# A change to a kernel

A Trainium2 kernel in raw Bass. Each change is traced through the code before it is run; then its result is given, and at the end why.

## The inputs

From the reference program:

~~~python
D_MODEL = 1024
BATCH = 1
SEQ = 256
DEPTH = 2
GRID_W = 64
CTX_LEN = 256
HEAD_DIM = 64
N_Q_HEADS = 8
N_KV_HEADS = 2
Q_PER_KV = N_Q_HEADS // N_KV_HEADS
ATTN_WIDTH = N_Q_HEADS * HEAD_DIM
KV_WIDTH = N_KV_HEADS * HEAD_DIM
N_FOURIER_GROUPS = 8
FOURIER_GROUP_DIM = 64
FOURIER_WIDTH = N_FOURIER_GROUPS * FOURIER_GROUP_DIM
MIX_WIDTH = ATTN_WIDTH + FOURIER_WIDTH
IN_WIDTH = ATTN_WIDTH + 2 * KV_WIDTH + FOURIER_WIDTH
WINDOW = 128
BLOCK = 128
FFN_HIDDEN = -(-8 * D_MODEL // (3 * 256)) * 256
ROPE_THETA = 10000.0
ROPE_PAIRS_PER_AXIS = HEAD_DIM // 4
RMS_EPS = 1e-6
N_MOD = 6
NEG_INF = -1e30
CHUNK = 64
D_RWKV = D_MODEL // 2
RWKV_HEAD = 64
RWKV_HEADS = D_RWKV // RWKV_HEAD
LORA_W = 64
LORA_A = 64
LORA_V = 32
LORA_G = 160
RWKV_GN_EPS = 64e-5
D_MLSTM = D_MODEL // 2
MLSTM_HEADS = 4
MLSTM_HEAD = D_MLSTM // MLSTM_HEADS
CONV_W = 4
MLSTM_NORM_EPS = 1e-5
D_FF = ((8 * D_MODEL // 3 + 255) // 256) * 256
NORM_EPS = 1e-6
HALF = 0.5
N_GATE = 2 * D_MODEL
def setup_inputs(seed=0):
    out = dict(first_inputs(seed))
    for name, value in second_inputs(seed + 1).items():
        if name != "x":
            out[name + "_2"] = value
    return out
def setup_inputs(seed=0):
    import zlib
    import numpy as np
    out = dict(_drawn_inputs(seed))
    spreads = {}
    factors = {'sink': 8.0,
     'rw_w_up_2': 4.106,
     'rw_a0_2': 3.311,
     'rw_k_k_2': 4.796,
     'rw_k_a_2': 2.863,
     'rw_gn_w_2': 3.502,
     'rw_gn_b_2': 7.171,
     'vres_bias_2': 62.32,
     'ml_conv_b_2': 8.0,
     'ml_i_bias_2': 64.0,
     'ml_norm_w_2': 3.248,
     'vres_down_2': 8.0,
     'vres_up_2': 8.0,
     'ffn2_norm_2': 3.263}
    for name, (base, spread) in spreads.items():
        noise = np.random.default_rng([zlib.crc32(name.encode()), seed]).standard_normal(out[name].shape)
        drawn = base * np.exp(spread * noise) if base else spread * noise
        out[name] = __import__('jax').numpy.asarray(drawn.astype(out[name].dtype))
    for name, factor in factors.items():
        out[name] = (out[name] * factor).astype(out[name].dtype)
    return out
~~~

## The kernel

This version passes the check below. Parts that the changes do not touch are left out, as marked.

~~~python
from contextlib import ExitStack
import numpy as np
import concourse.bass as bass
from concourse import mybir
F32 = mybir.dt.float32
F32R = mybir.dt.float32r
ALU = mybir.AluOpType
ACT = mybir.ActivationFunctionType
AX_X = mybir.AxisListType.X
P = 128
D = 1024
T = 256
KD = D // P
# ... lines 14 to 17 left out
HD = 64
QT = 4
CHUNK = 64
NC_ = T // CHUNK
UNITS = QT * NC_
RMS_EPS, GN_EPS, ML_EPS = 1e-6, 64e-5, 1e-5
R0, K0, V0, XWA, XG, MISC, MQ, MK, MO, MV, GATES = 0, 4, 8, 12, 13, 14, 15, 19, 23, 27, 31
ZT = MV
NT2 = GATES + 2 * KD
# ... lines 27 to 54 left out
LEVELS = [2, 4, 8, 16, 32]
C2, C2_N = spans([("ident", P), ("twice", P), ("fold", 2), ("ones", P), ("headones", P), ("headsum", QT * 8), ("headrow", QT * P),
                  ("restart", T), ("strict", CHUNK), ("incl", CHUNK), ("low1", CHUNK), ("up1", CHUNK),
                  ("eye", CHUNK)] + [(f"lev{m}", CHUNK) for m in LEVELS]
# ... lines 59 to 70 left out
def constants():
# ... lines 72 to 92 left out
    c1 = dict(cos=np.cos(ang).T[pair], sin=np.sin(ang).T[pair], rot=rot, dft=dft, chc=chc, chs=-chs,
# ... lines 94 to 114 left out
        for which in range(2):
            fold[strip * STRIP + which, which] = 1.0
    c2 = dict(ident=np.eye(P), twice=2.0 * np.eye(P), fold=fold, ones=np.ones((P, P)), headones=two, headsum=headsum.reshape(P, -1),
# ... lines 118 to 122 left out
              one=np.ones((P, 1)), **{f"lev{m}": block(m) for m in LEVELS}, **{"self": self_})
# ... lines 124 to 131 left out
def program(nc, wa, wd, c1_in, c2_in, vec_in, small_in, four_in, x_in, ctx_in, out):
    with ExitStack() as ctx:
# ... lines 134 to 140 left out
        nsq = sb("nsq", KD, T)
# ... lines 142 to 144 left out
        sg = sb("sg", 2, T)
        hid = sb("hid", 2, T)
# ... lines 147 to 157 left out
        with nc.sbuf_tensor("work", [P, WORK], F32) as work:
# ... lines 159 to 163 left out
        ps = ctx.enter_context(nc.psum_tensor("ps", [P, 8, 512], F32))
# ... lines 165 to 197 left out
        shared = top[0]
        raw = place(5, 2 * T)
        u_tok = place(4, 512)
        top[0] = max(top[0], shared + KD * 2 * T)
        mix = work[:, shared:shared + KD * 2 * T].rearrange("p (a b) -> p a b", b=2 * T)
        c1 = place(C1_N)
        wfour = place(LAYERS * QT, P)
        def const1(name):
            return c1[:, C1[name][0]:C1[name][1]]
        top[0] = 0
        S_ = [place(QT, T) for _ in range(12)]
        lw, aa, vg, gg, bon, lcum, e1, e2, e0, kk, bb, tmp = S_
        slot0 = top[0]
        diff = work[:, slot0:slot0 + 15 * T].rearrange("p (a b) -> p a b", b=T)
        at_, art, ws, aoff = (place(QT, T) for _ in range(4))
# ... lines 213 to 219 stand in the diff
        state = place(2, QT, HD)
        sdec = place(QT, HD)
        kt, bh, kh, khc, bhc = kk, bb, e0, lw, aa
        khc_t, bhc_t, v_t = vg, lcum, e2
        xs, xt = tmp, khc
        rr, nu, yy, yq = ws, aoff, at_, xs
# ... lines 226 to 232 stand in the diff
        row_m, row_f, row_g = (rows4[:, i, :] for i in range(3))
        ya, yb = gg, bhc
        inv_norm = tmp[0:8, 3, :]
        umix = work[:, 6 * QT * T:8 * QT * T].rearrange("p (a b) -> p a b", b=T)
        a_loaded = [sem("a_loaded0"), sem("a_loaded1")]
        d_loaded = [sem("d_loaded0"), sem("d_loaded1")]
        a_used, d_used = sem("a_used"), sem("d_used")
        early_loaded = [sem(f"early_loaded{i}") for i in range(ADA_EARLY)]
        in_loaded, vec_loaded, c2_loaded, const_loaded, small_loaded, out_stored = (
            sem(n) for n in ("in_loaded", "vec_loaded", "c2_loaded", "const_loaded", "small_loaded", "out_stored"))
        cs_zero, cs_ready, ada_early, ada_row, ada_turned, ada_free, gain_ready = (
            sem(n) for n in ("cs_zero", "cs_ready", "ada_early", "ada_row", "ada_turned", "ada_free", "gain_ready"))
        onto_scaled, onto_part = sem("onto_scaled"), sem("onto_part")
        norm_sq, norm_sum, norm_part, norm_tok, norm_rt, norm_rstd, norm_all, norm_scaled, norm_out = (
            sem(n) for n in ("norm_sq", "norm_sum", "norm_part", "norm_tok", "norm_rt", "norm_rstd", "norm_all",
# ... lines 248 to 265 left out
        mh_arg, mh_s, mh_em, mh_nd, mh_am, mh_pm, mh_ee, mh_ems, mh_dn, mh_abs, mh_rc, mh_h = (
            sem(f"mh_{n}") for n in ("arg", "s", "em", "nd", "am", "pm", "ee", "ems", "dn", "abs", "rc", "h"))
        t_hi_ready, t_half, t_even, t_done, t_free = (
            sem(n) for n in ("t_hi_ready", "t_half", "t_even", "t_done", "t_free"))
# ... lines 270 to 313 left out
        def ada_stage(name):
            return (f"ada{name}", A_ADA + ada_from[name], dict(ada_parts)[name], None)
# ... lines 316 to 340 left out
            return range(first, first + each[w]) if w <= PAIRS else []
        def ada_chunk(g):
            name = [m for m, _ in ada_parts if ada_from[m] <= g][-1]
            return chunk0[f"ada{name}"] + g - ada_from[name]
        def early_chunk(g):
            n = g - ada_from["early"]
            return n if 0 <= n < ADA_EARLY else None
        def fill(name):
            return range(ada_from[name], ada_from[name] + ADA_FILL)
        def wait(eng, semaphore, value, i=None, step=2):
            if i is not None:
                eng.wait_ge(semaphore, i * step + value)
            elif value > 0:
                eng.wait_ge(semaphore, value)
        def norm_bank(key):
            return 6 + n_id[key] % 2
# ... lines 357 to 369 stand in the diff
            return lambda k: mod[:, l * NMOD + part * KD + k, which:which + 1]
        def gain_of(l, i, which):
            return lambda k: gain[:, l, i, k, which:which + 1]
        def token_cols(l, which):
            return slice(which * T, which * T + T)
        block = ctx.enter_context(nc.Block())
        @block.sync
        def _(sp):
            def load_a(c, slot, src, wait=True):
                if wait:
                    sp.wait_ge(a_used, c - 1)
                sp.dma_start(ring_a[:, slot].rearrange("p a b c -> p (a b c)"), src).then_inc(a_loaded[slot], 16)
            def load_d(d, slot, src, wait=True):
                if wait:
                    sp.wait_ge(d_used, d - 1)
                sp.dma_start(ring_d[:, slot].rearrange("p a b -> p (a b)"), src).then_inc(d_loaded[slot], 16)
# ... lines 386 to 421 left out
            sp.dma_start(out, nsq[:, :, :]).then_inc(out_stored, 16)
            sp.wait_ge(out_stored, 16)
        @block.gpsimd
        def _(pool):
            def rest_h(key):
                sid = split_id[key]
                for k in range(KD):
                    pool.wait_ge(hh_ready, sid * KD + k + 1)
                    nc.gpsimd.tensor_tensor(h_lo[:, k, :], nsq[:, k, :], h_hi[:, k, :].bitcast(F32), ALU.subtract)\
# ... lines 431 to 436 left out
            for l in range(LAYERS):
# ... lines 438 to 440 left out
                def rest_t(t, i=None):
                    n, c = l * NT2 + t, chunk0[f"proj2{l}"] + t // 2
# ... lines 443 to 450 left out
                pool.wait_ge(t_even, l * ((NT2 - 1) // 2) + (T_VECTOR - 1) // 2 + 1)
                with pool.Fori(0, (NT2 - T_VECTOR) // 4) as i:
                    for u in range(4):
                        rest_t(T_VECTOR + u, i)
                for t in range(NT2 - (NT2 - T_VECTOR) % 4, NT2):
# ... lines 456 to 458 left out
        def _(act):
# ... lines 460 to 467 left out
            def norm(key, src, call=None, ready=None, onto=None, first=None, also=None, summed=None):
# ... lines 469 to 474 left out
                for i in range(PIECES):
# ... lines 476 to 482 left out
                    if summed is None:
                        nc.scalar.activation(nsq[:, k, :], src[:, k, :], ACT.Square).then_inc(norm_sq, 1)
# ... lines 485 to 489 left out
                    nc.scalar.activation(nsq[:, k, :], ps[:, i, :].rearrange("p (a t) -> p a t", t=T), ACT.Square,
                                         scale=0.5).then_inc(norm_sq, 1)
# ... lines 492 to 494 left out
                nc.scalar.copy(nrt[:, :], ps[:, norm_bank(key), 0:T]).then_inc(norm_part, 1)
# ... lines 496 to 498 left out
                nc.scalar.activation(nst[:, 0:2], ps[:, norm_bank(key), T:T + 2], ACT.Sqrt, bias=const("eps_rms"),
                                     scale=1.0 / D).then_inc(norm_rt, 1)
            def round_a(call, f, i=None):
# ... lines 502 to 505 left out
                for part in range(2):
                    nc.scalar.copy(w_hi[:, f % 2, part], ring_a[:, c % 2, part]).then_inc(hi_a, 1)
            def round_d(call, f, i=None):
# ... lines 509 to 512 left out
                nc.scalar.copy(d_hi[:, f % 2], ring_d[:, d % 2]).then_inc(hi_d, 1)
            def round_h(sid, modulated=None):
                for k in range(KD):
                    act.wait_ge(v_ready, sid * KD + k + 1)
                    if modulated is None:
                        nc.scalar.copy(h_hi[:, k, :], nsq[:, k, :]).then_inc(hh_ready, 1)
                    else:
                        gains, shift = modulated
                        nc.scalar.activation(nsq[:, k, :], hn[:, k, :], ACT.Identity, scale=gains(k), bias=shift(k))
                        nc.scalar.activation(h_hi[:, k, :], hn[:, k, :], ACT.Identity, scale=gains(k), bias=shift(k))\
                            .then_inc(hh_ready, 1)
            def ffn(call):
                round_a(call, 1)
                round_d(call, 0)
                def tile(f, i=None):
                    t = call * FT + f
                    wait(act, gu_done, t + 1, i)
                    wait(act, hid_mul, t - 1, i)
                    nc.scalar.activation(sg[:, f % 2, :], ps[:, 4 + f % 2, 0:T], ACT.Silu).then_inc(sg_ready, 1)
                    if f + 2 < FT:
                        round_a(call, f + 2, i)
                    if f + 1 < FT:
                        round_d(call, f + 1, i)
# ... lines 536 to 547 left out
            def empty(stage, i, dst, cols=slice(0, T)):
# ... lines 549 to 552 left out
                nc.scalar.copy(dst, src).then_inc(proj_free, 1)
            def fourier(call, l, which):
                for j in range(QT):
                    act.wait_ge(fo_dft, call * QT + j + 1)
                    nc.scalar.copy(fu[:, j, :], ps[:, j, :]).then_inc(fo_fu, 1)
                for j in range(QT):
                    act.wait_ge(fo_ch, call * QT + j + 1)
                    nc.scalar.copy(fm[:, j, :], ps[:, j, 0:T]).then_inc(fo_fm, 1)
                for j in range(QT):
                    act.wait_ge(fo_w, call * QT + j + 1)
                    nc.scalar.copy(mixin[:, QT + j, token_cols(l, which)], ps[:, j, T:2 * T]).then_inc(fo_out, 1)
            def attention(call, l, which):
                n_keys = 2 * T if which == 0 else T
                def exps(w, kv):
# ... lines 567 to 570 left out
                    nc.scalar.activation(probs[:, kv, 0:n_keys], ps[:, kv, 0:n_keys], ACT.Exp, scale=HD ** -0.5,
                                         bias=tiny[:, kv, 1:2], accum_out=tiny[:, kv, 2:3]).then_inc(at_exp, 1)
                def sinks(w, kv):
                    h = kv * 4 + w % 4
                    nc.scalar.activation(tiny[:, kv, 3:4], vcol("sink", l * 8 + h), ACT.Exp,
                                         bias=tiny[:, kv, 1:2]).then_inc(at_snk, 1)
                def turned(w, kv):
# ... lines 578 to 581 left out
                    nc.scalar.copy(pt[:, u % 2, 0:n_keys // P, :],
                                   ps[:, 2 + u % 2, 0:n_keys].rearrange("p (a b) -> p a b", b=P)).then_inc(at_pt, 1)
                def out_pair(w):
                    blk, j = w // 4, w % 4
                    act.wait_ge(at_pv, call * 16 + 2 * w + 2)
                    nc.scalar.copy(mixin[:, j, which * T + blk * P:which * T + (blk + 1) * P],
# ... lines 588 to 601 left out
            def ada(g):
# ... lines 603 to 607 left out
                nc.scalar.copy(ada_rows[:, u, :], ps[:, 4 + u, 0:T]).then_inc(ada_row, 1)
# ... lines 609 to 619 left out
            for l in range(LAYERS):
# ... lines 621 to 633 left out
                bank = 4 + tile0[stage] % 2
                nc.scalar.copy(raw[:, 0, 0:T], ps[:, bank, 0:T])
                nc.scalar.copy(kall[:, T:2 * T], ps[:, bank, T:2 * T]).then_inc(proj_free, 1)
# ... lines 637 to 661 left out
            for l in range(LAYERS):
# ... lines 663 to 667 left out
                def round_t(t, i=None):
                    n, c = l * NT2 + t, c0 + t // 2
                    if t % 2 == 0:
                        wait(act, a_loaded[c % 2], 16 * (c // 2 + 1), i, 16)
                    wait(act, t_done, n - 1, i, 4)
                    nc.scalar.copy(t_hi[:, t % 2], ring_a[:, c % 2, t % 2]).then_inc(t_hi_ready, 1)
                norm(("mix", l, 0), x[:, :, :], first=lambda: round_t(0), summed=3 + 2 * l)
                round_h(split_id[("mix", l, 0)])
                round_t(1)
# ... lines 677 to 680 left out
                def empty_t(t, i=None):
                    wait(act, t_done, l * NT2 + t + 1, i, 4)
                    to = z[:, t, 1:T + 1] if i is None else z[:, bass.ds(i * 4 + t, 1), 1:T + 1]
                    src = ps[:, 4 + t % 2, 0:T]
                    nc.scalar.activation(to, src if i is None else src.rearrange("p (a b) -> p a b", a=1), ACT.Copy)\
                        .then_inc(t_free, 1)
                    round_t(t + 2, i)
                def empty_values(t):
                    act.wait_ge(t_done, l * NT2 + t + 2)
                    both = ps[:, 5 if t == MV else 7, :].rearrange("p (b s n) -> p s b n", b=2, s=2)
                    for u in range(2):
                        j = t + u - MV
                        nc.scalar.copy(mv[:, :, j * P:(j + 1) * P], both[:, (t + u) % 2]).then_inc(t_free, 1)
                    round_t(t + 2)
                    round_t(t + 3)
                def empty_gate(t):
                    g = t - GATES
                    act.wait_ge(t_done, l * NT2 + t + 1)
                    nc.scalar.activation((gate_a if g < KD else gate_b)[:, g % KD, :], ps[:, gate_bank(t), 0:T], ACT.Sigmoid)\
                        .then_inc(t_free, 1)
                    if t + 2 < NT2:
                        round_t(t + 2)
# ... lines 703 to 710 left out
                nc.scalar.activation(tmp[:, 1, :], z[:, XG, 1:T + 1], ACT.Sigmoid)
                nc.scalar.activation(tmp[0:32, 2, :], z[0:32, MISC, 1:T + 1], ACT.Sigmoid).then_inc(rw_a, 1)
                empty_t(16)
                act.wait_ge(rw_p, RP.at("lw", l))
                for j in range(QT):
                    ins = nc.scalar.activation(lw[:, j, :], ps[:, j // 2, j % 2 * T:j % 2 * T + T], ACT.Sigmoid,
# ... lines 717 to 719 left out
                for j in range(QT):
                    ins = nc.scalar.activation(aa[:, j, :], ps[:, 2 + j // 2, j % 2 * T:j % 2 * T + T], ACT.Sigmoid,
# ... lines 722 to 725 left out
                nc.scalar.copy(gg, ps[:, 6:8, :].rearrange("p a (b t) -> p (a b) t", t=T)).then_inc(rw_a, 1)
                for t in range(18, 24):
                    empty_t(t)
                if l:
                    act.wait_ge(vres_p, 1)
                    for j in range(QT):
                        ins = nc.scalar.activation(vg[:, j, :], ps[:, j // 2, j % 2 * T:j % 2 * T + T], ACT.Sigmoid,
# ... lines 733 to 739 left out
                nc.scalar.activation(e0, e0, ACT.Exp).then_inc(rw_a, 1)
                nc.scalar.activation(e1, lcum, ACT.Exp).then_inc(rw_a, 1)
                nc.scalar.activation(e2, lcum, ACT.Exp, scale=-1.0).then_inc(rw_a, 1)
                def to_tokens(dst, banks):
                    src = ps[:, banks:banks + 2, :].rearrange("p b (u c) -> p (b u) c", c=P)
                    d = units(dst).rearrange("p (u o) c -> p u o c", o=2)
                    for odd in range(2):
                        for h in range(2):
                            ins = nc.scalar.copy(d[h * 64:h * 64 + 64, :, odd, :],
                                                 src[odd * 64:odd * 64 + 64, :, h * 64:h * 64 + 64])
                    return ins
                empty_values(MV)
                act.wait_ge(rw_p, RP.at("vt", l))
                act.wait_ge(rw_v, RV.at("kh", l))
                to_tokens(v_t, 2).then_inc(rw_a, 1)
                act.wait_ge(rw_p, RP.at("khct", l))
                to_tokens(khc_t, 0).then_inc(rw_a, 1)
                act.wait_ge(rw_p, RP.at("bhct", l))
                to_tokens(bhc_t, 4).then_inc(rw_a, 1)
                act.wait_ge(ml_p, MP.at("if", l))
                nc.scalar.activation(row_m, ps[0:4, 6, T:2 * T], ACT.Abs, bias=vcol(f"fb{l}", 0)[0:4]).then_inc(ml_a, 1)
                act.wait_ge(ml_a, MA.at("ab", l))
                nc.scalar.activation(row_m, row_m, ACT.Exp, scale=-1.0).then_inc(ml_a, 1)
                act.wait_ge(ml_a, MA.at("ex", l))
                nc.scalar.activation(row_m, row_m, ACT.Ln, bias=const("one")[0:4]).then_inc(ml_a, 1)
# ... lines 765 to 781 stand in the diff
                empty_gate(gates_at("mean", 1)[0])
                act.wait_ge(ml_p, MP.at("var", l))
                nc.scalar.activation(yb, ps[:, 2:4, :].rearrange("p a (b t) -> p (a b) t", t=T), ACT.Sqrt,
                                     bias=const("eps_ml"), scale=1.0 / P).then_inc(ml_a, 1)
                nc.scalar.activation(z[:, MO:MO + QT, 1:T + 1], z[:, MO:MO + QT, 1:T + 1], ACT.Sigmoid)\
                    .then_inc(ml_a, 1)
                for i in range(len(LEVELS)):
                    step = l * len(LEVELS) + i
                    for half in range(2):
                        act.wait_ge(lev_p, LP.at(f"w{half}", step))
                        nc.scalar.copy(units(ws)[:, half * 8:half * 8 + 8, :],
                                       ps[:, half, :].rearrange("p (u t) -> p u t", t=CHUNK)).then_inc(lev_a, 1)
                    for t in gates_at("level", i):
                        empty_gate(t)
                for c in range(NC_):
                    step = l * NC_ + c
                    act.wait_ge(ch_p, CP.at("r", step))
                    nc.scalar.copy(rr[:, :, c * CHUNK:(c + 1) * CHUNK],
                                   ps[:, 0, 0:QT * HD].rearrange("p (j v) -> p j v", v=HD)).then_inc(ch_a, 1)
                    for t in gates_at("chunk", c):
                        empty_gate(t)
                empty_gate(gates_at("y", 0)[0])
                act.wait_ge(rw_v, RV.at("s2", l))
                nc.scalar.activation(small_y[:, 4, :], small_y[:, 3, :], ACT.Sqrt, bias=const("eps_gn"),
                                     scale=1.0 / HD).then_inc(rw_a, 1)
                act.wait_ge(rw_p, RP.at("yT", l))
                src = ps[0:64, 0:4, :].rearrange("p b (u c) -> p (b u) c", c=P)
                for h in range(2):
                    ins = nc.scalar.copy(units(tmp)[h * 64:h * 64 + 64, :, :], src[:, :, h * 64:h * 64 + 64])
                ins.then_inc(rw_a, 1)
                empty_gate(gates_at("y", 1)[0])
# ... lines 813 to 818 left out
        def _(dve):
# ... lines 820 to 828 left out
            def ada(g, i=None):
# ... lines 830 to 833 left out
                nc.vector.tensor_tensor(
                    mod[:, to, :], ps[:, 4 + u, T:T + 4].rearrange("p (a b) -> p a b", b=2),
                    vec[:, bias][:, :, None].to_broadcast([P, 2, 2]), ALU.add).then_inc(ada_free, 1)
            def gains(done, chunks, which):
                dve.wait_ge(ada_free, chunks)
                parts = [(1, "pre_mix", 1.0), (2, "post_mix", 0.0), (4, "pre_ffn", 1.0), (5, "post_ffn", 0.0)]
                for l, i in which:
                    part, name, plus = parts[i]
                    v0, v1 = V[f"{name}{l}"]
                    ins = nc.vector.scalar_tensor_tensor(
                        gain[:, l, i], mod[:, l * NMOD + part * KD:l * NMOD + (part + 1) * KD, :], plus,
                        vec[:, v0:v1][:, :, None].to_broadcast([P, KD, 2]), ALU.add, ALU.mult)
                ins.then_inc(gain_ready, 1)
                dve.wait_ge(gain_ready, done)
            def norm(key, src, gains, dst, shifted=False, onto=None, also=None):
# ... lines 849 to 856 left out
                def scale(k):
                    return nc.vector.scalar_tensor_tensor(dst[:, k, :], src[:, k, :], gains(k), rstd_of(key),
                                                          ALU.mult, ALU.mult)
                if onto is not None:
                    m, step = onto_id[key], KD // PIECES
                    for i in range(PIECES + 1):
                        if i < PIECES:
                            for k in range(i * step, (i + 1) * step):
                                ins = scale(k)
# ... lines 866 to 872 left out
                for k in range(KD):
                    ins = scale(k)
# ... lines 875 to 891 left out
            def norm_split(key, src, call=None, gains=None):
# ... lines 893 to 898 left out
                for k in range(KD):
                    if gains is None:
                        ins = nc.vector.tensor_tensor(hn[:, k, :], src[:, k, :], rstd_of(key), ALU.mult)
                    else:
                        ins = nc.vector.scalar_tensor_tensor(nsq[:, k, :], src[:, k, :], gains(k), rstd_of(key),
                                                             ALU.mult, ALU.mult)
                    ins.then_inc(v_ready, 1)
            def ffn(call):
                rest_a(call, 1)
                rest_d(call, 0)
                def tile(f, i=None):
                    t = call * FT + f
                    wait(dve, sg_ready, t + 1, i)
                    nc.vector.tensor_tensor(hid[:, f % 2, :], sg[:, f % 2, :], ps[:, 4 + f % 2, T:2 * T], ALU.mult)\
                        .then_inc(hid_mul, 1)
                    wait(dve, hid_mul, t + 1, i)
                    wait(dve, dn_done, t - 1, i)
                    nc.vector.tensor_copy(hid_hi[:, f % 2, :], hid[:, f % 2, :]).then_inc(hid_rounded, 1)
                    wait(dve, hid_rounded, t + 1, i)
                    nc.vector.tensor_tensor(hid_lo[:, f % 2, :], hid[:, f % 2, :], hid_hi[:, f % 2, :].bitcast(F32),
                                            ALU.subtract).then_inc(hid_ready, 1)
                    if f + 2 < FT:
                        rest_a(call, f + 2, i)
                    if f + 1 < FT:
                        rest_d(call, f + 1, i)
# ... lines 924 to 976 left out
            for l in range(LAYERS):
# ... lines 978 to 993 left out
                cos, sin = (const1(n)[:, None, :].to_broadcast([P, 5, T]) for n in ("cos", "sin"))
# ... lines 995 to 1041 left out
            def wide(bank):
                return ps[:, bank:bank + 2, :].rearrange("p a (b t) -> p (a b) t", t=T)
            dve.wait_ge(norm_out, n_id[("post_ffn", 1, 0)] + 1)
            for l in range(LAYERS):
# ... lines 1046 to 1048 left out
                p0 = l * NT2
# ... lines 1050 to 1061 left out
                for t in range(MIXED):
                    rows = slice(0, P) if t != MISC else slice(0, 32)
                    zz = z[rows, t, 1:T + 1]
                    dve.wait_ge(t_free, p0 + t + 1)
# ... lines 1066 to 1129 left out
                pc = units(e1)[:, :, CHUNK - 1:CHUNK].to_broadcast([P, UNITS, CHUNK])
                nc.vector.tensor_tensor(units(khc), units(kh), pc, ALU.mult).then_inc(rw_v, 1)
                nc.vector.tensor_tensor(units(bhc), units(bh), pc, ALU.mult).then_inc(rw_v, 1)
                dve.wait_ge(t_free, p0 + MK + QT)
                for tap in range(4):
                    if tap:
                        dve.wait_ge(ml_v, MVS.at(f"c{tap - 1}", l))
                    for k in range(2 * QT):
                        zz = z[:, MQ + k, 1:T + 1 - tap]
                        if tap == 0:
                            ins = nc.vector.tensor_scalar(nsq[:, k, :], zz, vcol(f"tap3{l}", k),
                                                          vcol(f"conv_b{l}", k), ALU.mult, ALU.add)
                        else:
                            ins = nc.vector.scalar_tensor_tensor(nsq[:, k, tap:T], zz, vcol(f"tap{3 - tap}{l}", k),
                                                                 nsq[:, k, tap:T], ALU.mult, ALU.add)
# ... lines 1145 to 1149 left out
                nc.vector.tensor_scalar(row_f, ps[0:4, 6, T:2 * T], vcol(f"fb{l}", 0)[0:4], 0.0, ALU.add, ALU.min)\
                    .then_inc(ml_v, 1)
                m("mn")
                nc.vector.tensor_tensor(row_g, row_f, row_m, ALU.subtract).then_inc(ml_v, 1)
                m("lf")
                ones_row = const("one")[0:4].to_broadcast([4, T])
                nc.vector.tensor_tensor_scan(row_f, ones_row, row_g, 0.0, ALU.mult, ALU.add).then_inc(ml_v, 1)
                m("F")
                nc.vector.scalar_tensor_tensor(row_g, ps[0:4, 6, 0:T], vcol(f"ib{l}", 0)[0:4], row_f,
                                               ALU.add, ALU.subtract).then_inc(ml_v, 1)
                m("g")
                nc.vector.tensor_tensor_scan(row_m, ones_row, row_g, 0.0, ALU.mult, ALU.max).then_inc(ml_v, 1)
                m("M")
                nc.vector.tensor_tensor(row_f, row_f, row_m, ALU.add).then_inc(ml_v, 1)
                m("fm")
                nc.vector.tensor_scalar(row_m, row_m, -1.0, None, ALU.mult).then_inc(ml_v, 1)
                def masked(dst, bank, mask):
                    return nc.vector.tensor_tensor(
                        dst.rearrange("p j (c t) -> p j c t", t=CHUNK),
                        ps[:, bank:bank + 2, :].rearrange("p b (j c t) -> p (b j) c t", c=NC_, t=CHUNK),
                        const(mask)[:, None, None, :].to_broadcast([P, QT, NC_, CHUNK]), ALU.mult)
                def next_level(i):
                    nc.vector.tensor_tensor(
                        units(aoff), units(at_), const(f"lev{LEVELS[i]}")[:, None, :].to_broadcast([P, UNITS, CHUNK]),
                        ALU.mult).then_inc(lev_g, 1)
                eye = const("eye")[:, None, :].to_broadcast([P, UNITS, CHUNK])
# ... lines 1176 to 1180 left out
                nc.vector.tensor_tensor(units(xt), units(at_),
                                        const("up1")[:, None, :].to_broadcast([P, UNITS, CHUNK]), ALU.mult)\
# ... lines 1183 to 1190 left out
                dve.wait_ge(rw_p, RP.at("art", l))
                masked(art, 4, "incl").then_inc(rw_v, 1)
                for h in range(5):
                    r = l * 4 + h
                    if h < 4:
                        dve.wait_ge(mh_arg, r + 1)
                        if r >= 2:
                            dve.wait_ge(mh_ee, r - 1)
                        nc.vector.tensor_tensor(am[:, h % 2, :], ps[:, h % 2, 0:T + P], const("tri"), ALU.add)\
                            .then_inc(mh_am, 1)
                        dve.wait_ge(mh_ee, r + 1)
                        dve.wait_ge(mh_s, r + 1)
                        if r >= 2:
                            dve.wait_ge(mh_nd, r - 1)
                        nc.vector.scalar_tensor_tensor(pm[:, h % 2, :], ps[:, 2 + h % 2, 0:T + P], float(P) ** -0.5,
# ... lines 1206 to 1214 stand in the diff
                            .then_inc(mh_abs, 1)
                        dve.wait_ge(mh_abs, r + 1)
                        nc.vector.reciprocal(dn[:, o, :], dn[:, o, :]).then_inc(mh_rc, 1)
                        dve.wait_ge(mh_rc, r + 1)
                        nc.vector.tensor_tensor(hN[:, h - 1, :], ps[:, 6 + o, 0:T], dn[:, o, :], ALU.mult)\
                            .then_inc(mh_h, 1)
                dve.wait_ge(ml_p, MP.at("mu", l))
                nc.vector.scalar_tensor_tensor(hc, wide(0), -1.0 / P, hN, ALU.mult, ALU.add).then_inc(ml_v, 1)
                next_level(0)
                def standardise(j):
                    nc.vector.reciprocal(yb[:, j, :], yb[:, j, :]).then_inc(ml_v, 1)
                    m(f"rec{j}")
                    nc.vector.tensor_tensor(hc[:, j, :], hc[:, j, :], yb[:, j, :], ALU.mult).then_inc(ml_v, 1)
                    m(f"hs{j}")
                    nc.vector.scalar_tensor_tensor(yb[:, j, :], hc[:, j, :], vcol(f"ml_w{l}", j),
                                                   z[:, MO + j, 1:T + 1], ALU.mult, ALU.mult).then_inc(ml_v, 1)
                for i in range(len(LEVELS)):
                    step = l * len(LEVELS) + i
                    if i + 1 < len(LEVELS):
                        dve.wait_ge(lev_p, LP.at("w1", step))
                        next_level(i + 1)
                    for half in range(2):
                        us = slice(half * 8, half * 8 + 8)
                        dve.wait_ge(lev_p, LP.at(f"x{half}", step))
                        for buf, bank in ((xs, 2), (xt, 4))[i == len(LEVELS) - 1:]:
                            ins = nc.vector.tensor_tensor(
                                units(buf)[:, us, :], units(buf)[:, us, :],
                                ps[:, bank + half, :].rearrange("p (u t) -> p u t", t=CHUNK), ALU.subtract)
# ... lines 1243 to 1248 left out
                for c in range(NC_):
                    step = l * NC_ + c
                    if c == 0:
                        nc.vector.memset(state[:, 0], 0.0).then_inc(ch_v, 1)
                    elif c < NC_ - 1:
                        dve.wait_ge(ch_v, CV.at("s", step - 1))
                        nc.vector.tensor_tensor(
                            sdec, state[:, c % 2],
                            e1[:, :, c * CHUNK + CHUNK - 1:c * CHUNK + CHUNK].to_broadcast([P, QT, HD]),
                            ALU.mult).then_inc(ch_v, 1)
                    dve.wait_ge(ch_p, CP.at("u", step))
                    nc.vector.tensor_scalar(nu[:, :, c * CHUNK:(c + 1) * CHUNK],
                                            ps[:, 1, 0:QT * HD].rearrange("p (j v) -> p j v", v=HD), -1.0, None,
                                            ALU.mult).then_inc(ch_v, 1 if c < NC_ - 1 else CV.count)
                    if c == NC_ - 1:
# ... lines 1264 to 1273 left out
                wide_stat = lambda i: small_y[:, i, :][:, :, None].to_broadcast([P, UNITS, HD])
                dve.wait_ge(ch_p, CP.at("y", l * NC_ + NC_ - 1))
# ... lines 1276 to 1297 left out
                dve.wait_ge(t_free, (l + 1) * NT2)
                for n in range(KD):
# ... lines 1300 to 1304 left out
                    nc.vector.tensor_tensor(umix[:, n, :], ps[:, 4 + n % 2, 0:T], gate_a[:, n, :], ALU.mult)\
                        .then_inc(br_part, 1)
                    nc.vector.tensor_tensor(xs[:, n % 2, :], ps[:, 4 + n % 2, T:2 * T], gate_b[:, n, :], ALU.mult)\
# ... lines 1308 to 1320 left out
            norm(("final", 0, 0), x, lambda k: vcol("final", k), nsq)
        @block.tensor
        def _(pe):
            ones, ident = const("ones"), const("ident")
# ... lines 1325 to 1354 left out
            def norm_sums(key):
                n, bank = n_id[key], norm_bank(key)
                if n:
                    pe.wait_ge(norm_rstd, n)
                for k in range(KD):
                    strip = slice(k % STRIPS * STRIP, (k % STRIPS + 1) * STRIP)
                    pe.wait_ge(norm_sq, PIECES * n + k * PIECES // KD + 1)
                    mm = nc.tensor.matmul(ps[strip, bank, 0:T], ones[:, 0:STRIP], nsq[:, k, :], start=(k < STRIPS),
                                          stop=(k >= KD - STRIPS), tile_position=(0, strip.start))
                mm.then_inc(norm_sum, 1)
            def norm_tokens(key):
                n, bank = n_id[key], norm_bank(key)
                pe.wait_ge(norm_part, n + 1)
                for b in range(2):
                    mm = nc.tensor.matmul(ps[:, bank, T + b:T + b + 1], nrt[:, b * P:(b + 1) * P],
                                          const("fold")[:, 0:1], start=True, stop=True)
                mm.then_inc(norm_tok, 1)
            def norm_spread(key):
                n, bank = n_id[key], norm_bank(key)
                pe.wait_ge(norm_rstd, n + 1)
                for b in range(2):
                    mm = nc.tensor.matmul(ps[:, bank, T + b * P:T + (b + 1) * P],
                                          nst[:, 2 + b:3 + b].to_broadcast([P, P]), ident, start=True, stop=True)
# ... lines 1378 to 1480 left out
            def attention(call, l, which):
# ... lines 1482 to 1485 left out
                def scores(w):
                    blk, j = w // 4, w % 4
                    pe.wait_ge(at_exp, call * 16 + 2 * w)
                    for kv in range(2):
                        half = slice(kv * HD, kv * HD + HD)
                        q = qr[half, j, blk * P:(blk + 1) * P] if which == 0 else \
                            raw[half, 1 + j, T + blk * P:T + (blk + 1) * P]
                        nc.tensor.matmul(ps[:, kv, 0:n_keys], q, keys[half, :], start=True, stop=True)\
                            .then_inc(at_sc, 1)
                def turn(w):
                    for kv in range(2):
# ... lines 1497 to 1500 left out
                        for b in range(n_keys // P):
                            mm = nc.tensor.transpose(ps[:, 2 + kv, b * P:(b + 1) * P], pn[:, kv, b * P:(b + 1) * P],
                                                     ident)
                        mm.then_inc(at_tr, 1)
                def values(w):
# ... lines 1506 to 1509 left out
                    for b in range(nb):
                        for kv in range(2):
                            half = slice(kv * HD, kv * HD + HD)
                            mm = nc.tensor.matmul(ps[half, 6 + w % 2, 0:P], v_tok[:, 4 - nb + b, half], pt[:, kv, b, :],
# ... lines 1514 to 1593 left out
            for l in range(LAYERS):
# ... lines 1595 to 1597 left out
                p0, c0 = l * NT2, chunk0[f"proj2{l}"]
                def tile_here(t, part, i=None):
# ... lines 1600 to 1603 left out
                    else:
                        wait(pe, t_even, l * ((NT2 - 1) // 2) + t // 2 + 1, i, 2)
                def tile(t, i=None, bank=4):
                    wait(pe, t_free, p0 + t - 1, i, 4)
                    for k in range(KD):
                        if t == 0:
                            split_here(("mix", l, 0), k)
                        if k % (KD // 2) == 0:
                            tile_here(t, k // (KD // 2), i)
                        mm = split_product(ps[:, bank + t % 2, 0:T],
                                           (t_hi[:, t % 2, k, :], t_lo[:, t % 2, k, :], h_hi[:, k, :], h_lo[:, k, :]),
                                           start=(k == 0), stop=(k == KD - 1))
                    mm.then_inc(t_done, 1)
                def value_tiles(t):
                    pe.wait_ge(t_free, p0 + t)
# ... lines 1619 to 1628 left out
                    mm.then_inc(t_done, 2)
# ... lines 1630 to 1639 left out
                half = lambda j: slice(j % 2 * T, j % 2 * T + T)
                cols = lambda j: slice(j * P, j * P + P)
                for j in range(QT):
                    mm = nc.tensor.matmul(ps[:, j // 2, half(j)], wa_up[0:64, cols(j)], tmp[0:64, 0, :],
                                          start=True, stop=True)
                mm.then_inc(rw_p, 1)
                for j in range(QT):
                    mm = nc.tensor.matmul(ps[:, 2 + j // 2, half(j)], wa_up[64:128, cols(j)], z[64:128, XWA, 1:T + 1],
                                          start=True, stop=True)
                mm.then_inc(rw_p, 1)
                for j in range(QT):
                    nc.tensor.matmul(ps[:, 6 + j // 2, half(j)], g_up[:, cols(j)], tmp[:, 1, :], start=True, stop=False)
                    mm = nc.tensor.matmul(ps[:, 6 + j // 2, half(j)], m_up[0:32, cols(j)], tmp[0:32, 2, :],
# ... lines 1653 to 1656 left out
                if l:
                    pe.wait_ge(rw_a, RA.at("sw", l))
                    for j in range(QT):
                        mm = nc.tensor.matmul(ps[:, j // 2, half(j)], m_up[VROW:P, cols(j)], z[VROW:P, MISC, 1:T + 1],
# ... lines 1661 to 1675 left out
                for j in range(QT):
                    mm = nc.tensor.matmul(ps[:, j // 2, half(j)], hr[0:8, cols(j)], inv_norm, start=True, stop=True)
                mm.then_inc(rw_p, 1)
                pe.wait_ge(rw_v, RV.at("rkr", l))
                for j in range(QT):
                    mm = nc.tensor.matmul(ps[:, 2 + j // 2, half(j)], const("headones"), bon[:, j, :],
                                          start=True, stop=True)
                mm.then_inc(rw_p, 1)
                def to_tokens(src, bank):
                    for j in range(QT):
                        for b in range(2):
                            mm = nc.tensor.transpose(ps[:, bank + j // 2, (j % 2 * 2 + b) * P:(j % 2 * 2 + b + 1) * P],
                                                     src[:, j, b * P:(b + 1) * P], ident)
# ... lines 1689 to 1693 left out
                pe.wait_ge(t_free, p0 + MISC + 1)
# ... lines 1695 to 1699 left out
                pe.wait_ge(t_free, p0 + MV + 2)
# ... lines 1701 to 1703 left out
                def unit(v, u, h):
                    j, c = u // NC_, u % NC_
                    return v[h * HD:h * HD + HD, j, c * CHUNK:(c + 1) * CHUNK]
                def out_unit(bank, u, h):
                    return ps[h * HD:h * HD + HD, bank + u // 8, u % 8 * CHUNK:(u % 8 + 1) * CHUNK]
                def per_unit(bank, left, right, us=range(UNITS)):
                    for u in us:
                        for h in range(2):
                            mm = nc.tensor.matmul(out_unit(bank, u, h), unit(left, u, h), unit(right, u, h),
                                                  start=True, stop=True)
                    return mm
                rt = z[:, R0:R0 + QT, 1:T + 1]
                pe.wait_ge(rw_a, RA.at("bhct", l))
                per_unit(4, bh, kt).then_inc(rw_p, 1)
                per_unit(0, kt, bh).then_inc(rw_p, 1)
                per_unit(2, kh, rt).then_inc(rw_p, 1)
                pe.wait_ge(ml_v, MVS.at("g", l))
                pe.wait_ge(t_free, p0 + GATES)
                per_unit(6, kh, kt).then_inc(rw_p, 1)
                pe.wait_ge(rw_v, RV.at("at", l))
                per_unit(4, bh, rt).then_inc(rw_p, 1)
                pe.wait_ge(ml_v, MVS.at("nm", l))
                pe.wait_ge(ml_a, MA.at("silu", l))
                pe.wait_ge(rw_v, RV.at("art", l))
# ... lines 1728 to 1734 stand in the diff
                        c = slice(0, T) if b == 0 else slice(T, T + P)
                        w = c.stop - c.start
                        nc.tensor.matmul(ps[:, o, c], g[:, b * P:(b + 1) * P], pick.to_broadcast([4, w]),
                                         start=True, stop=False)
                        mm = nc.tensor.matmul(ps[:, o, c], pick.to_broadcast([4, P]), neg_m[:, b * P:T],
                                              start=False, stop=True)
                    mm.then_inc(mh_arg, 1)
                    if h >= 2:
                        pe.wait_ge(mh_pm, r - 1)
                    for b in range(2):
                        c = slice(0, T) if b == 0 else slice(T, T + P)
# ... lines 1746 to 1760 stand in the diff
                    for c0_, left in ((0, lambda b: mv[:, b, h * P:(h + 1) * P]), (T, lambda b: ones)):
                        nc.tensor.matmul(ps[:, 6 + o, c0_:c0_ + T], left(0), pm[:, o, 0:T], start=True, stop=False)
# ... lines 1763 to 1769 stand in the diff
                    mm = nc.tensor.matmul(ps[:, j // 2, half(j)], ones, hN[:, j, :], start=True, stop=True)
                mm.then_inc(ml_p, 1)
                tile(gates_at("mean", 1)[0])
                pe.wait_ge(ml_a, MA.at("hq", l))
                for j in range(QT):
                    mm = nc.tensor.matmul(ps[:, 2 + j // 2, half(j)], ones, hN[:, j, :], start=True, stop=True)
                mm.then_inc(ml_p, 1)
                pe.wait_ge(ml_a, MA.at("hsd", l))
                for i in range(len(LEVELS)):
                    step = l * len(LEVELS) + i
                    pe.wait_ge(lev_g, step + 1)
                    for b in range(2):
# ... lines 1782 to 1788 stand in the diff
                        pe.wait_ge(lev_a, LA.at(f"w{b}", step))
# ... lines 1790 to 1797 stand in the diff
                    step = l * NC_ + c
                    def sums(out, pairs):
                        for j in range(QT):
                            for h in range(2):
                                rows = slice(h * HD, h * HD + HD)
                                for i, (left, right) in enumerate(pairs):
                                    mm = nc.tensor.matmul(out(j, rows), left(j, rows), right(j, rows), start=(i == 0),
                                                          stop=(i == len(pairs) - 1))
                        return mm
                    def here(v):
                        return lambda j, rows: v[rows, j, c * CHUNK:(c + 1) * CHUNK]
                    old = lambda j, rows: state[rows, c % 2, j, :]
                    narrow = lambda bank: lambda j, rows: ps[rows, bank, j * HD:(j + 1) * HD]
                    if c:
                        pe.wait_ge(ch_v, CV.at("s", step - 1))
                    carried = [(here(kt), old)] if c else []
                    sums(narrow(0), [(here(mt), here(v_t))] + carried).then_inc(ch_p, 1)
                    tile(gates_at("chunk", c)[0], bank=6)
# ... lines 1816 to 1818 left out
                    if c < NC_ - 1:
                        sums(narrow(4), [(here(khc_t), here(v_t)), (here(bhc_t), here(nu))]).then_inc(ch_p, 1)
                    carried = [(here(rt), old)] if c else []
                    sums(lambda j, rows: ps[rows, 2 + j // 2, j % 2 * T + c * CHUNK:j % 2 * T + (c + 1) * CHUNK],
                         carried + [(here(mrt), here(v_t)), (here(art), here(nu))])\
                        .then_inc(ch_p, 1 if c < NC_ - 1 else 2)
# ... lines 1825 to 1831 left out
                tile(gates_at("y", 0)[0], bank=6)
                pe.wait_ge(ml_v, MVS.at(f"yb{QT - 1}", l))
                chunk_here(chunk0[f"br{l}"], chunk0[f"br{l}"] % 2)
                pe.wait_ge(ch_v, CV.at("s", l * NC_ + NC_ - 1))
# ... lines 1836 to 1838 left out
                for u in range(UNITS):
                    j, c = u // NC_, u % NC_
                    mm = nc.tensor.transpose(ps[0:64, u // 4, u % 4 * P:(u % 4 + 1) * P],
                                             yy[:, j, c * CHUNK:(c + 1) * CHUNK], ident)
                mm.then_inc(rw_p, 1)
                tile(gates_at("y", 1)[0], bank=6)
# ... lines 1845 to 1950 left out
~~~

## The check

Each version is built for the chip and then run in the instruction-level simulator with its race detector on. The run must end, and the outputs must be finite and agree with the reference within bounds. A version can fail by a data race, a semaphore race, a deadlock, NaN or inf, wrong values, a read of memory that it has not written, or a refusal by the build. The simulator fills memory that was never written with NaN and refuses most reads of bytes that still belong to an earlier tile.

## Change 1, to the kernel above

~~~diff
--- before.py
+++ after.py
@@ -213,7 +213,7 @@
         assert top[0] >= SPLIT
         z = place(ZT, T + 1)
         mt, mrt = (z[:, a:a + QT, 1:T + 1] for a in (K0, V0))
-        gate_a, gate_b = nsq, z[:, MQ:MQ + KD, 1:T + 1]
+        gate_a, gate_b = z[:, MQ:MQ + KD, 1:T + 1], nsq
         mv = place(2, 512)
         small = place(SM_N)
         rows_at = top[0]
@@ -226,7 +226,8 @@
         small_y = place(8, UNITS)
         am, ee, pm = (v.rearrange("p a b -> p (a b)")[:, 0:2 * (T + P)].rearrange("p (a b) -> p a b", b=T + P)
                       for v in (bh, kh, ws))
-        dn, ems = aoff[:, 0:2, :], aoff[:, 2:4, :]
+        dn = aoff[:, 0:2, :]
+        ems = [v[:, i, :] for v in (sg, hid) for i in range(2)]
         hN = aa
         hc = mv.rearrange("p a b -> p (a b)").rearrange("p (a b) -> p a b", b=T)
         rows4 = work[0:4, rows_at:rows_at + 3 * T].rearrange("p (a b) -> p a b", b=T)
@@ -357,13 +358,11 @@
         def rstd_of(key):
             return ps[:, norm_bank(key), T:2 * T]
         def gates_at(what, i):
-            if what == "mean":
-                return [GATES + i]
-            if what == "level":
-                return [GATES + 2 + 2 * i, GATES + 3 + 2 * i] if i < len(LEVELS) - 1 else []
-            return [GATES + 2 * len(LEVELS) + (i if what == "chunk" else NC_ + i)]
+            if what == "level" and i == len(LEVELS) - 1:
+                return []
+            return [GATES + dict(head=0, mean=4, level=6, chunk=10, y=14)[what] + i]
         def gate_bank(t):
-            return (4 if t < GATES + 2 else 6) + t % 2
+            return (4 if t < GATES + 6 else 6) + t % 2
         def last_of_chunk(t):
             return t % 2 == 1 or t == NT2 - 1
         def shift_of(l, part, which):
@@ -765,17 +764,26 @@
                 empty_values(MV + 2)
                 act.wait_ge(ml_v, MVS.at("c3", l))
                 nc.scalar.activation(nsq[:, :, :], nsq[:, :, :], ACT.Silu).then_inc(ml_a, 1)
+                def empty_head(h):
+                    t = gates_at("head", h)[0]
+                    act.wait_ge(t_done, l * NT2 + t + 1)
+                    nc.scalar.copy(gate_a[:, h, :], ps[:, gate_bank(t), 0:T]).then_inc(t_free, 1)
+                    round_t(t + 2)
+                act.wait_ge(mh_em, l + 1)
+                nc.scalar.activation(sg[:, :, :], ps[:, 4, :].rearrange("p (a b) -> p a b", b=T), ACT.Exp, scale=-1.0)
+                nc.scalar.activation(hid[:, :, :], ps[:, 5, :].rearrange("p (a b) -> p a b", b=T), ACT.Exp, scale=-1.0)\
+                    .then_inc(mh_ems, 1)
                 for h in range(4):
                     r = l * 4 + h
                     act.wait_ge(mh_am, r + 1)
                     if r >= 2:
                         act.wait_ge(mh_pm, r - 1)
                     nc.scalar.activation(ee[:, h % 2, :], am[:, h % 2, :], ACT.Exp).then_inc(mh_ee, 1)
-                    act.wait_ge(mh_em, r + 1)
-                    if r >= 2:
-                        act.wait_ge(mh_dn, r - 1)
-                    nc.scalar.activation(ems[:, h % 2, :], ps[:, 4 + h % 2, 0:T], ACT.Exp, scale=-1.0)\
-                        .then_inc(mh_ems, 1)
+                    if h:
+                        empty_head(h - 1)
+                empty_head(3)
+                act.wait_ge(t_free, l * NT2 + gates_at("mean", 0)[0])
+                nc.scalar.activation(gate_a[:, 0:4, :], gate_a[:, 0:4, :], ACT.Sigmoid)
                 empty_gate(gates_at("mean", 0)[0])
                 act.wait_ge(ml_v, MVS.at("hc", l))
                 nc.scalar.activation(hN, hc, ACT.Square).then_inc(ml_a, 1)
@@ -1206,9 +1214,9 @@
                                                        ee[:, h % 2, :], ALU.mult, ALU.mult).then_inc(mh_pm, 1)
                     if h >= 1:
                         r, o = r - 1, (h - 1) % 2
-                        dve.wait_ge(mh_ems, r + 1)
+                        dve.wait_ge(mh_ems, l + 1)
                         dve.wait_ge(mh_nd, r + 1)
-                        nc.vector.scalar_tensor_tensor(dn[:, o, :], ps[:, 6 + o, T:2 * T], -1.0, ems[:, o, :],
+                        nc.vector.scalar_tensor_tensor(dn[:, o, :], ps[:, 6 + o, T:2 * T], -1.0, ems[h - 1],
                                                        ALU.mult, ALU.max).then_inc(mh_dn, 1)
                         dve.wait_ge(mh_dn, r + 1)
                         nc.vector.tensor_tensor(dn[:, o, :], ps[:, 6 + o, T:2 * T], dn[:, o, :], ALU.max)\
@@ -1728,7 +1736,7 @@
                 def front(h):
                     r, o = l * 4 + h, h % 2
                     pick = ident[0:4, h:h + 1]
-                    g, neg_m, f_m = row_g, row_m, row_f
+                    g, neg_m = row_g, row_m
                     if h >= 2:
                         pe.wait_ge(mh_am, r - 1)
                     for b in range(2):
@@ -1746,15 +1754,18 @@
                         mm = nc.tensor.matmul(ps[:, 2 + o, c], nsq[:, QT + h, b * P:(b + 1) * P], nsq[:, h, b * P:T],
                                               start=True, stop=True)
                     mm.then_inc(mh_s, 1)
-                    if h >= 2:
-                        pe.wait_ge(mh_ems, r - 1)
-                    nc.tensor.matmul(ps[:, 4 + o, 0:T], pick.to_broadcast([4, P]), f_m, start=True, stop=True)\
-                        .then_inc(mh_em, 1)
+                for h in range(4):
+                    mm = nc.tensor.matmul(ps[:, 4 + h // 2, half(h)], ident[0:4, h:h + 1].to_broadcast([4, P]), row_f,
+                                          start=True, stop=True)
+                mm.then_inc(mh_em, 1)
                 front(0)
                 for h in range(4):
                     r, o = l * 4 + h, h % 2
                     if h < 3:
                         front(h + 1)
+                    if h == 0:
+                        pe.wait_ge(mh_ems, l + 1)
+                    tile(gates_at("head", h)[0])
                     pe.wait_ge(mh_pm, r + 1)
                     if h >= 2:
                         pe.wait_ge(mh_h, r - 1)
@@ -1763,7 +1774,6 @@
                         mm = nc.tensor.matmul(ps[:, 6 + o, c0_ + P:c0_ + T], left(1), pm[:, o, T:T + P],
                                               start=False, stop=True)
                     mm.then_inc(mh_nd, 1)
-                pe.wait_ge(mh_ems, l * 4 + 4)
                 tile(gates_at("mean", 0)[0])
                 pe.wait_ge(mh_h, l * 4 + 4)
                 for j in range(QT):
@@ -1782,7 +1792,7 @@
                         if i:
                             pe.wait_ge(lev_v, LV.at(f"x{b}", step - 1))
                         per_unit(0, aoff, xs, range(b * 8, b * 8 + 8)).then_inc(lev_p, 1)
-                    for t in gates_at("level", i)[:1]:
+                    for t in gates_at("level", i):
                         tile(t, bank=6)
                     for b in range(2):
                         us = range(b * 8, b * 8 + 8)
@@ -1790,8 +1800,6 @@
                         if i < len(LEVELS) - 1:
                             per_unit(2, xt, ws, us)
                         per_unit(4, ws, xt, us).then_inc(lev_p, 1)
-                    for t in gates_at("level", i)[1:]:
-                        tile(t, bank=6)
                 pe.wait_ge(lev_v, LV.at("x1", l * len(LEVELS) + len(LEVELS) - 1))
                 pe.wait_ge(rw_a, RA.at("bhct", l))
                 for c in range(NC_):
~~~

### Trace

1. The diff, hunk by hunk.
   - `gate_a` becomes z slots MQ.., `gate_b` becomes `nsq`.
   - `ems` becomes four [P,T] views of `sg` and `hid`; `dn` stays in `aoff[:, 0:2]`.
   - `gates_at` is renumbered: head 0, mean 4, level 6, chunk 10, y 14. The `gate_bank` limit is now GATES+6.
   - ACT: two wide Exps over banks 4 and 5 with one `mh_ems` increment, new `empty_head`, an own-queue `t_free` wait, and a Sigmoid in place.
   - DVE: waits `mh_ems` at l+1 and reads `ems[h - 1]`.
   - PE: the `row_f` matmuls leave `front` and go into banks 4 and 5 with one `mh_em` increment. Head tiles are added, the old `mh_ems` waits go, and each level has one tile.

2. Numbering. GATES=31, NT2=47. Head gives 31–34, mean 35, 36, level 37–40 (i=4 gives []), chunk 41–44, y 45, 46. That is 16 tiles, each once and in ascending order on PE and on ACT.

3. Banks. `tile` writes `bank + t % 2`. Tiles 31–36 use the default 4: banks 5,4,5,4,5,4. `gate_bank` gives 4+t%2 for t<37, the same. Tiles 37–46 are called with `bank=6`: tile 37 goes to bank 7, and `gate_bank` gives 7. The reader and the writer agree.

4. Is gate_a's new place dead when head 0 is copied? z slots 15–22 are MQ and MK, and the printed reads are the four convolution taps on DVE. ACT passes `MVS.at("c3", l)` before the Silu, so every tap has completed before `empty_head(0)` writes slot 15. `mt` and `mrt` occupy slots 4–11, and MO starts at 23. Nothing overlaps.

5. Is `nsq` free for gate_b? The first gate_b write is g=8, tile 39, in level 2. The score matmuls read `nsq[:, QT + h]` and `nsq[:, h]`, and the last is in front(3), before tile 33. ACT waits for `t_done` of tile 39, which PE issues much later, and matmuls complete in program order. At the end `umix` reads gate_a and the `xs` product reads gate_b for the same n. The calls that next refill `nsq` are left out, so only the printed part is judged.

6. `row_f` matmuls. Four products: h=0,1 into bank 4 halves 0 and 1, h=2,3 into bank 5. `half` is the PE lambda, still used that way for hN. K is 4 partitions, ident[0:4] against rows 0:4, output 256 columns. Each is a complete start/stop group, so a later start that clears written bits of the bank harms no accumulation. PE has waited for `nm`, after `fm`, so `row_f` is final. It has also waited for `rw_v` "art", so DVE has finished reading banks 4 and 5 in `masked(art, 4, ...)`.

7. The Exps. ACT waits `mh_em` ≥ l+1: 1, then 2, each with one increment per layer. Bank 4 goes to sg, bank 5 to hid; `ems` is [sg0, sg1, hid0, hid1], which matches h=0..3. The increment sits on the second Exp. The Trainium skill's PSUM page states that the ScalarE queue is strict FIFO, so the first Exp precedes it in issue; the unmarked first instruction followed by a marked last one also covers it. DVE waits `mh_ems` ≥ l+1 before it reads.

8. Do `sg` and `hid` still have readers in another phase? The printed uses are in `ffn`: ACT writes sg, DVE reads it and writes and reads hid. In layer 1 ACT reaches the Exps only after the norm and mixing waits that depend on DVE work following the FFN. After the head loop ACT waits for `hc`, which DVE issues after all the ems reads, before it can write sg in the next FFN. Ordered both ways. Shapes are [P,2,T] on each side.

9. Does tile 31 overwrite bank 5 too early? At h=0 PE waits `mh_ems` ≥ l+1, both Exps done, then runs tile 31 in bank 5; tile 32 in bank 4 comes later. The removed `l*4+4` wait has no job left, since this one covers both banks.

10. Supply of rounded weights. `empty_values(29)` rounds 31 and 32. `empty_head(0..3)` rounds 33, 34, 35, 36; mean rounds 37, 38, and so on to 46. `round_t(33)` waits `t_done` ≥ 47l+32, tiles 0–31 done, which `empty_head(0)` already awaited. The `t_hi` slot t%2 is thus free.

11. Can the head loop lock up? PE: em, front0, front1, tile31, pm0, nd0, front2, tile32, pm1, nd1, front3, tile33, pm2, nd2, tile34, pm3, nd3, tile35.
    - Tile 32 needs `t_free` ≥ 47l+31, already met by the value tiles.
    - DVE's pm1 needs ee1, which ACT issues before `empty_head(0)`; no dependence on tile 32.
    - Tile 33 needs tile 31 freed by `empty_head(0)`, which comes after ee1.
    - pm2 needs ee2. ACT gets there after tile 31 and waits am2 and pm0; am2 needs arg2 from front2 and, in DVE order, nd0. All are earlier on PE.
    - Tile 34 needs tile 32 freed by `empty_head(1)`, after ee2. PE has passed pm2, so ee2 exists.
    - pm3 needs ee3, after `empty_head(1)`; am3 follows DVE's work on nd1, issued.
    - Tile 35 needs tile 33 freed by `empty_head(2)`, after ee3. Available.
    No cycle.

12. The reused memories `am`, `ee`, `pm`: the DVE waits on `mh_ee` and `mh_nd` for r≥2 remain, as do ACT's on `mh_pm` and PE's on `mh_am`. ACT's removed `mh_dn` wait protected a two-slot ems; there are now four slots, each written once per layer.

13. In-place Sigmoid. ACT waits `t_free` ≥ 47l+35, that is tiles 0–34 freed, exactly after `empty_head(3)`, so its read of four copied rows is ordered by completion. Later `empty_gate` calls write g=4 and up. DVE reads gates only after `t_free` ≥ 47(l+1), raised by later ACT instructions. The value is the sigmoid of the same product, as before.

14. Mean and level banks. Tile 36 lies in bank 4, and level 0's `per_unit(4, ...)` writes that bank. PE first waits for `hsd`; in ACT's order the Sqrt follows `empty_gate(36)`. Tile 35 in bank 5 was emptied earlier. Level tiles use banks 6 and 7, whose nd readers are covered by `mh_h` ≥ 4l+4.

15. Levels and chunks. Tile 39 needs tile 37 freed, which ACT does in level 0. Tile 41 (chunk 0) needs tile 39, freed in level 2. Tile 46 needs tile 44, freed and its successor rounded in chunk 3, before the y phase. ACT's w copies precede its gate in each level, and PE issues w before the tile and x after it; ACT is waiting on neither x nor a later tile. The removed second tile carried only waits of its own.

16. New operands: ACT reads PSUM [P,2,256] within one bank and writes SBUF; the PE output is fp32 within one bank. No new SBUF allocation is made.

17. Weighing: the riskiest accesses are tile 31 over bank 5, closed by `pe.wait_ge(mh_ems, l + 1)`, and the head copies over z MQ slots, closed by `MVS.at("c3", l)`. No fault was met in the printed lines; what remains is reuse of z or `nsq` in unseen lines. A pass is forecast.

Verdict before the run: it passes the check (chance of passing: 88 in 100).

### Result

The version passed the check. It also gave the right result on a Trainium2 chip.

## Why change 1 passed

A near version failed with a data race:

~~~text
RaceCondition: Single-core race (core 0)
READ(work) without proper synchronization with prior op WRITE(work) which is Activation instruction #957, but this READ is only synchronized with Activation instructions through #955.
Prior Instruction I-2697 : ACT TensorCopy wait:S[t_done]>=34 out=[dt.float32@work_set+20754:[[27000, 128], [1, 256]]] in=[dt.float32@ps_set+2560:[[4096, 128], [1, 256]]]  update:S[t_free]++1
Current Instruction I-2705 : ACT Activation out=[dt.float32@work_set+20240:[[27000, 128], [257, 4], [1, 256]]] in=[dt.float32@work_set+20240:[[27000, 128], [257, 4], [1, 256]], 0, 1, 0] func=ActivationFunctionType.Sigmoid 
~~~

From that version to this one:

~~~diff
--- before.py
+++ after.py
@@ -783,4 +783,5 @@
                         empty_head(h - 1)
                 empty_head(3)
+                act.wait_ge(t_free, l * NT2 + gates_at("mean", 0)[0])
                 nc.scalar.activation(gate_a[:, 0:4, :], gate_a[:, 0:4, :], ACT.Sigmoid)
                 empty_gate(gates_at("mean", 0)[0])
~~~

The tightest place is the in-place Sigmoid over `gate_a[:, 0:4, :]`. It reads four rows that the `empty_head` copies wrote on the same engine. The earlier `t_done` waits do not order the last two of those copies, h = 2 and h = 3, against ACT's own later read. The line that keeps it right is `act.wait_ge(t_free, l * NT2 + gates_at("mean", 0)[0])`: in layer 0 it waits for 35, which counts tiles 0 to 34, all four head tiles (31 to 34) among them.

The near version lacks only that line. The message names ACT TensorCopy I-2697, with `S[t_done]>=34`, so t = 33 and h = 2. Its output offset 20754 is 20240 + 2 × 257, row 2 of the view that Activation I-2705 reads as `[257, 4]`. The Sigmoid was ordered only with Activation instructions through #955, and the copy is #957. The h = 3 copy likely had the same gap; the message does not name it.

The deciding rule, as the message shows it: on ACT, a later read of what an earlier instruction wrote needs a wait that covers that write or an explicit drain, and queue order is not enough. The Trainium skill's page on VectorE's DRAIN reports stale same-engine reads in particular cases, a ScalarE accumulator used as the next `scale` among them. This copy-to-Sigmoid pair without the wait was not run on a chip. The passing version was, and gave the right result.

The trace in hindsight. The forecast was right. Step 13 decided it: it read the `t_free` wait as 47l+35, tiles 0 to 34 freed, and tied it to completion of the four copied rows, which is what the near version lost. Step 17 put tile 31 and the z copies first as the riskiest accesses, but step 13 had already closed the Sigmoid. The result settles the doubts about reuse of z and `nsq` in left-out lines, and step 8's ordering of `sg` and `hid` across phases, which rested partly on left-out waits.

To carry over. When a direct PSUM-to-SBUF activation is split into a copy and a later in-place activation on the same engine, check that a semaphore wait between them counts every copy, including the last, because the checker does not accept queue order there.
